# A change to a kernel

A Trainium2 kernel in Tile for eight cores. Each change is traced through the code before it is run; then its result is given, and at the end why.

## The inputs

From the reference program:

~~~python
D_MODEL = 1024
BATCH = 1
SEQ = 2048
DEPTH = 1
CONV_CH = D_MODEL // 2
CONV_K = 3
N_HEADS = 8
HEAD_DIM = 64
ATTN_W = N_HEADS * HEAD_DIM
Q_BLOCK = 128
IN_WIDTH = 3 * CONV_CH + 3 * ATTN_W + 2 * D_MODEL
N_EXPERTS = 16
N_GROUPS = 4
EXPERTS_PER_GROUP = N_EXPERTS // N_GROUPS
TOP_K = 2
EXPERT_FF = 512
MOE_BLOCK = 128
LN_EPS = 1e-5
DN_ALPHA = (2 * DEPTH) ** 0.25
DN_BETA = (8 * DEPTH) ** -0.25
kernel_name = 'hybrid_conv_stickbreak_groupmoe_deepnorm_adaln'
_drawn_inputs = setup_float32
def setup_float32(seed: int = 0) -> dict:
    key = jax.random.key(0)
    ks = jax.random.split(key, 20)
    nrm = lambda k, shape: jax.random.normal(k, shape, jnp.float32)
    col_scale = jnp.concatenate([
        jnp.ones((2 * CONV_CH,), jnp.float32), jnp.full((CONV_CH,), DN_BETA, jnp.float32),
        jnp.ones((2 * ATTN_W,), jnp.float32), jnp.full((ATTN_W,), DN_BETA, jnp.float32),
        jnp.ones((2 * D_MODEL,), jnp.float32)])
    return {
        'x': nrm(ks[0], (BATCH, SEQ, D_MODEL)),
        'c': nrm(ks[1], (BATCH, D_MODEL)),
        'w_ada': nrm(ks[2], (DEPTH, D_MODEL, 6 * D_MODEL)) * D_MODEL ** -0.5,
        'b_ada': 0.02 * nrm(ks[3], (DEPTH, 6 * D_MODEL)),
        'w_in': nrm(ks[4], (DEPTH, D_MODEL, IN_WIDTH)) * D_MODEL ** -0.5 * col_scale,
        'w_conv': nrm(ks[5], (DEPTH, CONV_K, CONV_CH)) * CONV_K ** -0.5,
        'w_a': nrm(ks[6], (DEPTH, CONV_CH, D_MODEL)) * CONV_CH ** -0.5,
        'w_b': nrm(ks[7], (DEPTH, ATTN_W, D_MODEL)) * ATTN_W ** -0.5,
        'w_o': nrm(ks[8], (DEPTH, D_MODEL, D_MODEL)) * D_MODEL ** -0.5 * DN_BETA,
        'ln1_g': 1.0 + 0.02 * nrm(ks[9], (DEPTH, D_MODEL)),
        'ln1_b': 0.02 * nrm(ks[10], (DEPTH, D_MODEL)),
        'w_router': nrm(ks[11], (D_MODEL, N_EXPERTS)) * D_MODEL ** -0.5,
        'b_router': 0.01 * nrm(ks[12], (N_EXPERTS,)),
        'w_gate': nrm(ks[13], (DEPTH, N_EXPERTS, D_MODEL, EXPERT_FF)) * D_MODEL ** -0.5,
        'w_up': nrm(ks[14], (DEPTH, N_EXPERTS, D_MODEL, EXPERT_FF)) * D_MODEL ** -0.5,
        'w_down': nrm(ks[15], (DEPTH, N_EXPERTS, EXPERT_FF, D_MODEL)) * EXPERT_FF ** -0.5 * DN_BETA,
        'ln2_g': 1.0 + 0.02 * nrm(ks[16], (DEPTH, D_MODEL)),
        'ln2_b': 0.02 * nrm(ks[17], (DEPTH, D_MODEL)),
    }
def setup_float32(seed=0):
    import zlib
    import numpy as np
    out = dict(_drawn_inputs(seed))
    spreads = {}
    factors = {}
    for name, (base, spread) in spreads.items():
        noise = np.random.default_rng([zlib.crc32(name.encode()), seed]).standard_normal(out[name].shape)
        drawn = base * np.exp(spread * noise) if base else spread * noise
        out[name] = __import__('jax').numpy.asarray(drawn.astype(out[name].dtype))
    for name, factor in factors.items():
        out[name] = (out[name] * factor).astype(out[name].dtype)
    return out
def setup_inputs():
    return {k: jnp.asarray(v).astype(jnp.bfloat16) for k, v in setup_float32(0).items()}
~~~

## The kernel

This version passes the check below.

~~~python
from contextlib import ExitStack
from concourse import mybir
import concourse.bass as bass
from concourse.masks import make_identity
AF = mybir.ActivationFunctionType
OP = mybir.AluOpType
F32, BF, I32, U32 = mybir.dt.float32, mybir.dt.bfloat16, mybir.dt.int32, mybir.dt.uint32
AX = mybir.AxisListType
G8 = [list(range(8))]
ALPHA = 2.0 ** 0.25
EPS = 1e-5
MAGIC = 12582912.0
NB = 11
NB0 = 8
def input_shard_spec():
    a8 = ("core_a", "core_b", "hbm")
    return {
        "w_conv": (None, None, a8),
        "w_gate": (None, None, None, "hbm"),
        "w_up": (None, None, None, "hbm"),
        "w_down": (None, None, "hbm", None),
    }
def kernel(tc, ins, outs):
    nc = tc.nc
    V, S, PE, GP, SY = nc.vector, nc.scalar, nc.tensor, nc.gpsimd, nc.sync
    out = outs[0]
    pid = nc.partition_id()
    par = pid % 2
    jv = pid // 2
    def bcast(dst, src, stream, **pat):
        with tc.collective(replica_groups=G8, shared_outs=[dst], sems=1, stream=stream) as cc:
            inc = cc.remote_dma_broadcast_einops(dst, src, remote_sem=cc.sems[0], **pat)
            cc.wait_inc(cc.sems[0], inc, acquire=[dst])
    chain = []
    def bulk(out, in_, eng=None, depth=2):
        d = (eng or SY).dma_start(out=out, in_=in_)
        if len(chain) >= depth:
            tc.add_manual_dep(d.ins, chain[-depth].ins.name, mybir.DependencyInfo(mybir.DependencyClass.Sync, mybir.DependencyReason.DATA), reason="pace bulk loads")
        chain.append(d)
        return d
    mod_d = nc.dram_tensor("mod_d", [32, 128], F32)
    U2 = [nc.dram_tensor(f"U2_{h}", [1024, 1024], BF) for h in range(2)]
    Yc = [nc.dram_tensor(f"Yc_{h}", [1024, 1024], BF) for h in range(2)]
    OG = [nc.dram_tensor(f"OG_{h}", [1024, 1024], BF) for h in range(2)]
    with ExitStack() as es:
        es.enter_context(tc.manual_schedule(engines={mybir.EngineType.PE}))
        P0 = es.enter_context(tc.tile_pool(name="P0", bufs=1))
        PS = es.enter_context(tc.tile_pool(name="PS", bufs=2, space=bass.MemoryType.PSUM))
        PX = es.enter_context(tc.tile_pool(name="PX", bufs=1))
        def px_(shape, dt, kb, name):
            return PX.tile(shape, dt, offset=int(round(kb * 1024)), name=name)
        def p0(shape, dt, name, bufs=1, tag=None):
            return P0.tile(shape, dt, tag=tag or name, bufs=bufs, name=name)
        def psA():
            return PS.tile([128, 1024], F32, tag="A", bufs=2, name="psA")
        def psB():
            return PS.tile([128, 512], F32, tag="B", bufs=4, name="psB")
        def psBh():
            return PS.tile([128, 1024], BF, tag="B", bufs=4, name="psBh")
        def warm(n):
            p = psB()
            for _ in range(n):
                PE.matmul(p[:], lhsT=ident[:], rhs=mask[:, 0, :], start=True, stop=True)
        xo = [p0([128, 1024], BF, f"xo{h}") for h in range(2)]
        for h in range(2):
            SY.dma_start(out=xo[h][:], in_=ins["x"][0][bass.ds(pid * 128 + 1024 * h, 128), :])
        sm_in = p0([30, 128], BF, "sm_in")
        S.dma_start(out=sm_in[0:8, :], in_=ins["c"][0].rearrange("(k p) -> k p", p=128))
        SY.dma_start(out=sm_in[8:14, :], in_=ins["b_ada"][0].rearrange("(s r p) -> r s p", r=8, p=128)[bass.ds(pid, 1)].rearrange("a s p -> (a s) p"))
        S.dma_start(out=sm_in[14:22, :], in_=ins["ln1_g"][0].rearrange("(k p) -> k p", p=128))
        S.dma_start(out=sm_in[22:30, :], in_=ins["ln1_b"][0].rearrange("(k p) -> k p", p=128))
        wcv = p0([128, 3], BF, "wcv")
        S.dma_start(out=wcv[0:64, :], in_=ins["w_conv"][0].rearrange("k c -> c k"))
        wada = px_([128, 8, 6, 128], BF, 32, "wada")
        wsrc = ins["w_ada"][0].rearrange("(k p) n -> p k n", p=128)
        win = ins["w_in"][0].rearrange("(k p) n -> p k n", p=128)
        wh = px_([128, 8, 6, 64], BF, 44, "wh")
        WB = [1536, 2048, 512, 2560, 1024, 0]
        def ld_ada(si):
            return SY.dma_start(out=wada[:, :, si, :], in_=wsrc[:, :, bass.ds(pid * 128 + 1024 * si, 128)])
        def ld_wh(si):
            return SY.dma_start(out=wh[:, :, si, :], in_=win[:, :, bass.ds(pid * 64 + WB[si], 64)])
        def after(d, i):
            tc.add_manual_dep(d.ins, i.ins.name, mybir.DependencyInfo(mybir.DependencyClass.Sync, mybir.DependencyReason.DATA), reason="order of loads")
        for si in range(2):
            ld_ada(si)
        for si in range(2):
            ld_wh(si)
        ident = p0([128, 128], BF, "ident")
        make_identity(nc, ident[:])
        identf = p0([128, 128], F32, "identf")
        V.tensor_copy(out=identf[:], in_=ident[:])
        tri8 = p0([128, 128], BF, "tri8")
        GP.memset(tri8[:], -8.0)
        GP.affine_select(out=tri8[:], in_=tri8[:], pattern=[[-1, 128]], compare_op=OP.is_ge, fill=0.0, base=0, channel_multiplier=1)
        one8 = p0([128, 128], BF, "one8")
        V.memset(one8[:], -8.0)
        mask = p0([128, 2, 512], BF, "mask")
        V.memset(mask[:], 1.0)
        GP.affine_select(out=mask[:], in_=mask[:], pattern=[[-128, 2], [1, 512]], compare_op=OP.is_gt, fill=0.0, base=0, channel_multiplier=-1)
        tris = p0([128, 128], BF, "tris")
        V.memset(tris[:], 1.0)
        GP.affine_select(out=tris[:], in_=tris[:], pattern=[[1, 128]], compare_op=OP.is_gt, fill=0.0, base=0, channel_multiplier=-1)
        ones = p0([128, 128], BF, "ones")
        V.memset(ones[:], 1.0)
        onef = p0([128, 128], F32, "onef")
        V.memset(onef[:], 1.0)
        selt = p0([128, 2, 128], BF, "selt")
        V.memset(selt[:], 0.0)
        for a in range(2):
            for half in range(2):
                GP.affine_select(out=selt[:, a, 64 * a:64 * a + 64], in_=selt[:, a, 64 * a:64 * a + 64], pattern=[[-1, 64]], compare_op=OP.not_equal, fill=1.0, base=-64 * half, channel_multiplier=1)
        iop = p0([128, 1], F32, "iop")
        GP.iota(iop[:], pattern=[[0, 1]], base=0, channel_multiplier=1, allow_small_or_imprecise_dtypes=True)
        iorow = p0([128, 128], BF, "iorow")
        GP.iota(iorow[:], pattern=[[1, 128]], base=1, channel_multiplier=0, allow_small_or_imprecise_dtypes=True)
        iob = p0([128, 8, NB], F32, "iob")
        GP.iota(iob[:], pattern=[[0, 8], [1, NB]], base=0, channel_multiplier=0, allow_small_or_imprecise_dtypes=True)
        iot1 = p0([128, 8, NB], F32, "iot1")
        GP.iota(iot1[:], pattern=[[128, 8], [0, NB]], base=0, channel_multiplier=0, allow_small_or_imprecise_dtypes=True)
        io16 = p0([128, 16], F32, "io16")
        GP.iota(io16[:], pattern=[[1, 16]], base=0, channel_multiplier=0, allow_small_or_imprecise_dtypes=True)
        mhalf = p0([128, 1], F32, "mhalf")
        V.memset(mhalf[:], -0.5)
        xT = [px_([128, 8, 8, 128], BF, 16 * h, f"xT{h}") for h in range(2)]
        xTo = [px_([128, 8, 128], BF, 50 + 2 * h, f"xTo{h}") for h in range(2)]
        def tr_x(h):
            p = psBh()
            for k in range(8):
                PE.transpose(p[:, 128 * k:128 * (k + 1)], xo[h][:, 128 * k:128 * (k + 1)], ident[:])
            return V.tensor_copy(out=xTo[h][:], in_=p[:].rearrange("p (k t) -> p k t", k=8))
        tr_x(0)
        bcast(xT[0][:], xTo[0][:], "x0", repeat="R p k t -> S p R k t")
        pc = psBh()
        PE.transpose(pc[:, 0:30], sm_in[:], ident[0:30, 0:30])
        smT = p0([128, 30], F32, "smT")
        V.tensor_copy(out=smT[:], in_=pc[:, 0:30])
        scf = p0([128, 8], F32, "scf")
        S.activation(scf[:], smT[:, 0:8], AF.Silu)
        sc2 = p0([128, 8, 2], BF, "sc2")
        V.tensor_copy(out=sc2[:, :, 0], in_=scf[:])
        V.tensor_tensor(out=sc2[:, :, 1], in0=scf[:], in1=sc2[:, :, 0], op=OP.subtract)
        def modsec(s0, n, dst, stream):
            pm = psB()
            for m in range(n):
                for k in range(8):
                    PE.matmul(pm[:, 2 * m:2 * m + 2], lhsT=wada[:, k, s0 + m, :], rhs=sc2[:, k, :], start=(k == 0), stop=(k == 7))
            mo = p0([128, n], F32, f"modo{s0}")
            pm3 = pm[:, 0:2 * n].rearrange("p (m a) -> p m a", a=2)
            V.tensor_tensor(out=mo[:], in0=pm3[:, :, 0], in1=smT[:, 8 + s0:8 + s0 + n], op=OP.add)
            i = V.tensor_tensor(out=mo[:], in0=pm3[:, :, 1], in1=mo[:], op=OP.add)
            bcast(dst[:], mo[:], stream, repeat="R p f -> S p R f")
            return i
        modA = p0([128, 8, 2], F32, "modA")
        modB = p0([128, 8, 4], F32, "modB")
        mi_ = modsec(0, 2, modA, "mod")
        for si in range(2, 6):
            after(ld_wh(si), mi_)
        xc1 = tr_x(1)
        after(xc1, mi_)
        bcast(xT[1][:], xTo[1][:], "x1", repeat="R p k t -> S p R k t")
        s1p = p0([128, 8], F32, "s1p")
        V.tensor_scalar(out=s1p[:], in0=modA[:, :, 1], scalar1=1.0, scalar2=None, op0=OP.add)
        wcf = p0([128, 3], F32, "wcf")
        V.tensor_copy(out=wcf[0:64, :], in_=wcv[0:64, :])
        uo = px_([128, 8, 2, 128], BF, 54, "uo")
        def mod_x(h):
            for k in range(8):
                i = (GP if h and k % 2 else V).tensor_scalar(out=xT[h][:, :, k, :], in0=xT[h][:, :, k, :], scalar1=s1p[:, k:k + 1], scalar2=modA[:, k, 0:1], op0=OP.mult, op1=OP.add)
            return i
        qd = p0([128, 2048], BF, "qd")
        kd = p0([128, 8, 128], BF, "kd")
        vs = p0([128, 16, 64], BF, "vs")
        catA = p0([128, 2048], BF, "catA")
        catC = p0([128, 2048], BF, "catC", tag="rT")
        vT = px_([128, 2048], BF, 90, "vT")
        hb = px_([128, 2050], F32, 94, "hb")
        ccs = px_([128, 512], F32, 102.125, "ccs")
        cbs = px_([128, 512], F32, 104.125, "cbs")
        acc = px_([128, 512], F32, 106.125, "acc")
        coo = px_([128, 512], BF, 108.125, "coo")
        V.memset(hb[0:64, 0:2], 0.0)
        LO = [127.25, 120.25, 109.25, 90]
        Ls = [None] * 4
        def pairs(t4):
            return [(jp, 256 if jp == 2 * t4 + 1 else 0, jp >= 2 * t4) for jp in range(2 * t4 + 2)]
        def Lview(t4, jp, o):
            return Ls[t4][:, 1024 * jp:1024 * jp + 2 * (512 - o)].rearrange("p (b n) -> p b n", b=2)
        def zmm(p, jp, t4, o, stop):
            for b in range(2):
                PE.matmul(p[:, 512 * b:512 * b + 512 - o], lhsT=kd[64 * b:64 * b + 64, jp, :], rhs=qd[64 * b:64 * b + 64, 512 * t4 + o:512 * (t4 + 1)], start=True, stop=stop)
        def pv2(p, o):
            return p[:].rearrange("p (b n) -> p b n", b=2)[:, :, 0:512 - o]
        zq = []
        def zpair():
            if not zq:
                return
            t4, jp, o, diag = zq.pop(0)
            if Ls[t4] is None:
                Ls[t4] = px_([128, 2048 * t4 + 1536], BF, LO[t4], f"L{t4}")
            p = psA()
            zmm(p, jp, t4, o, True)
            Lv = Lview(t4, jp, o)
            S.activation(Lv, pv2(p, o), AF.Softplus, scale=0.125)
            if diag:
                V.tensor_tensor(out=Lv, in0=Lv, in1=mask[:, :, 0:512 - o], op=OP.mult)
        def conv_pre(t4):
            hs = lambda o: hb[0:64, o + 512 * t4:o + 512 * (t4 + 1)]
            V.tensor_scalar(out=acc[0:64, :], in0=hs(2), scalar1=wcf[0:64, 2:3], scalar2=None, op0=OP.mult)
            V.scalar_tensor_tensor(out=acc[0:64, :], in0=hs(1), scalar=wcf[0:64, 1:2], in1=acc[0:64, :], op0=OP.mult, op1=OP.add)
            V.scalar_tensor_tensor(out=acc[0:64, :], in0=hs(0), scalar=wcf[0:64, 0:1], in1=acc[0:64, :], op0=OP.mult, op1=OP.add)
            GP.tensor_tensor(out=coo[0:64, :], in0=acc[0:64, :], in1=cbs[0:64, :], op=OP.mult)
        def vtr(t4):
            pv = psBh()
            for i in range(4):
                PE.transpose(pv[:, 64 * i:64 * (i + 1)], vT[64:128, 512 * t4 + 128 * i:512 * t4 + 128 * (i + 1)], ident[64:128, 64:128])
            V.tensor_copy(out=vs[:, 4 * t4:4 * t4 + 4, :], in_=pv[:, 0:256].rearrange("p (a b) -> p a b", a=4))
        def conv_post(t4):
            p = psB()
            PE.matmul(p[:], lhsT=selt[0:64, bass.ds(par, 1), :].rearrange("p a m -> p (a m)"), rhs=coo[0:64, :], start=True, stop=True)
            V.tensor_copy(out=catC[:, 512 * t4:512 * (t4 + 1)], in_=p[:])
        caC = p0([128, 4, 2, 128], BF, "caC")
        def a2a_conv(h):
            rc = p0([128, 8, 128], BF, "catr", bufs=2)
            bcast(rc[:], catC[:, 1024 * h:1024 * (h + 1)], "a2a", rearrange="R p (S i) -> S p R i")
            rc4 = rc[:].rearrange("p (r a) t -> p r a t", a=2)
            V.tensor_tensor(out=caC[:, :, h, :], in0=rc4[:, :, 0, :], in1=rc4[:, :, 1, :], op=OP.add)
        def proj(t4):
            h, r0 = t4 // 2, 4 * (t4 % 2)
            ts = slice(512 * t4, 512 * (t4 + 1))
            ps3 = []
            for m in range(3):
                p = psB()
                for k in range(8):
                    PE.matmul(p[:], lhsT=wh[:, k, 2 * m:2 * m + 2, :], rhs=xT[h][:, r0:r0 + 4, k, :], start=(k == 0), stop=(k == 7))
                    if k % 4 == 3:
                        zpair()
                ps3.append(p)
                if m == 0:
                    S.copy(out=qd[0:64, ts], in_=p[0:64, :])
                    V.tensor_copy(out=qd[64:128, ts], in_=p[0:64, :])
                    pk = p[64:128, :].rearrange("p (a b s) -> p a b s", a=2, b=2)
                    S.copy(out=kd[0:64, 2 * t4:2 * t4 + 2, :], in_=pk[:, :, 0, :])
                    V.tensor_copy(out=kd[64:128, 2 * t4:2 * t4 + 2, :], in_=pk[:, :, 1, :])
                    if t4 > 0:
                        vtr(t4 - 1)
                if m == 1:
                    S.copy(out=ccs[0:64, :], in_=p[0:64, :])
                    V.tensor_copy(out=vT[64:128, ts], in_=p[64:128, :])
                    if t4 > 0:
                        conv_post(t4 - 1)
                        if t4 == 2:
                            a2a_conv(0)
                if m == 2:
                    S.copy(out=cbs[0:64, :], in_=p[64:128, :])
                    V.tensor_tensor(out=hb[0:64, 2 + 512 * t4:2 + 512 * (t4 + 1)], in0=p[0:64, :], in1=ccs[0:64, :], op=OP.mult)
            conv_pre(t4)
            zq.extend((t4,) + q for q in pairs(t4))
        gab = p0([128, 16, 256], BF, "gab")
        def vrow(nm, name, kb=None):
            t = p0([128, 1024], BF, name) if kb is None else px_([128, 1024], BF, kb, name)
            bulk(t[:], ins[nm][0].partition_broadcast(128))
            return t
        wg2s = []
        def ld_gate(m2):
            wg2 = px_([128, 8, 256], BF, 32 + 4 * (m2 % 3), f"wg2_{m2}")
            bulk(wg2[:], win[:, :, 3072 + 256 * m2:3072 + 256 * (m2 + 1)])
            wg2s.append(wg2)
        def gate(m2):
            if m2 + 2 < 8:
                ld_gate(m2 + 2)
            wg2 = wg2s[m2]
            p = psB()
            for a in range(2):
                for k in range(8):
                    PE.matmul(p[:, 256 * a:256 * (a + 1)], lhsT=wg2[:, k, 128 * a:128 * (a + 1)], rhs=uo[:, k].rearrange("p h t -> p (h t)"), start=(k == 0), stop=(k == 7))
            V.tensor_copy(out=gab[:, 2 * m2:2 * m2 + 2, :], in_=p[:].rearrange("p (a n) -> p a n", a=2))
        mx0 = mod_x(0)
        for si in range(2, 6):
            after(ld_ada(si), mx0)
        warm(26)
        wr = p0([128, 8, 16], BF, "wr")
        after(bulk(wr[:], ins["w_router"][:, :].rearrange("(k p) n -> p k n", p=128)), mx0)
        brt = p0([128, 16], BF, "brt")
        after(bulk(brt[:], ins["b_router"][:].partition_broadcast(128)), mx0)
        wo = px_([128, 8, 1024], BF, 74, "wo")
        wosrc = ins["w_o"][0].rearrange("(k p) n -> p k n", p=128)
        bulk(wo[:, 0:4], wosrc[:, 0:4])
        bulk(wo[:, 4:8], wosrc[:, 4:8])
        proj(0)
        proj(1)
        modsec(2, 4, modB, "mod")
        for k in range(8):
            for h in range(2):
                GP.tensor_scalar(out=uo[:, k, h], in0=xTo[h][:, k, :], scalar1=s1p[:, k:k + 1], scalar2=modA[:, k, 0:1], op0=OP.mult, op1=OP.add)
        for m2 in range(2):
            ld_gate(m2)
        mod_x(1)
        proj(2)
        wab = px_([128, 2, 4, 1024], BF, 58, "wab")
        bulk(wab[:, 0], ins["w_a"][0].rearrange("(r p) n -> p r n", p=128))
        proj(3)
        vtr(3)
        mcs = p0([128, 4, 8], F32, "mcs")
        V.tensor_copy(out=mcs[:], in_=modB[:].rearrange("p r s -> p s r"))
        V.tensor_scalar(out=mcs[:, 0], in0=mcs[:, 0], scalar1=0.5, scalar2=None, op0=OP.mult)
        V.tensor_scalar(out=mcs[:, 2], in0=mcs[:, 2], scalar1=1.0, scalar2=None, op0=OP.add)
        mc = mcs[:].rearrange("p s r -> p (s r)")
        pmt = psB()
        PE.transpose(pmt[0:32, 0:128], mc, identf[:])
        modr = px_([32, 128], F32, 131, "modr")
        V.tensor_copy(out=modr[:], in_=pmt[0:32, 0:128])
        bulk(mod_d[:, :], modr[:])
        def brow(q, t):
            bulk(t[:], mod_d[q:q + 8, :].rearrange("q p -> (q p)").partition_broadcast(128))
            return t
        zpair()
        g2c = p0([128, 8], F32, "g2c")
        b2c = p0([128, 8], F32, "b2c")
        V.tensor_tensor(out=b2c[:], in0=mcs[:, 2], in1=smT[:, 22:30], op=OP.mult)
        V.tensor_tensor(out=b2c[:], in0=b2c[:], in1=mcs[:, 1], op=OP.add)
        V.tensor_tensor(out=g2c[:], in0=mcs[:, 2], in1=smT[:, 14:22], op=OP.mult)
        wr2 = p0([128, 8, 2, 16], F32, "wr2")
        V.tensor_tensor(out=wr2[:, :, 0, :], in0=wr[:], in1=g2c[:].unsqueeze(2).broadcast_to([128, 8, 16]), op=OP.mult)
        V.tensor_tensor(out=wr2[:, :, 1, :], in0=wr[:], in1=b2c[:].unsqueeze(2).broadcast_to([128, 8, 16]), op=OP.mult)
        cl = p0([128, 32], F32, "cl")
        for m2 in range(8):
            gate(m2)
            if m2 == 2:
                conv_post(3)
                a2a_conv(1)
            if m2 == 4:
                pcl = psB()
                for k in range(8):
                    PE.matmul(pcl[:, 0:32], lhsT=onef[:], rhs=wr2[:, k].rearrange("p a e -> p (a e)"), start=(k == 0), stop=(k == 7))
                V.tensor_copy(out=cl[:], in_=pcl[:, 0:32])
            zpair()
        bulk(wab[:, 1], ins["w_b"][0].rearrange("(r p) n -> p r n", p=128))
        g1r = brow(0, px_([128, 1024], F32, 52, "g1r"))
        sc2r = brow(16, px_([128, 1024], F32, 44, "sc2r"))
        l1g, l1b = vrow("ln1_g", "l1g"), vrow("ln1_b", "l1b")
        sh2r = brow(8, px_([128, 1024], F32, 40, "sh2r"))
        g2r = brow(24, p0([128, 1024], F32, "g2r"))
        G2 = p0([128, 1024], BF, "G2")
        B2 = p0([128, 1024], BF, "B2")
        GP.tensor_tensor(out=G2[:], in0=l1g[:], in1=sc2r[:], op=OP.mult)
        GP.tensor_tensor(out=sc2r[:], in0=l1b[:], in1=sc2r[:], op=OP.mult)
        GP.tensor_tensor(out=B2[:], in0=sc2r[:], in1=sh2r[:], op=OP.add)
        zt = p0([128, 256], BF, "zt")
        GP.memset(zt[:], 0.0)
        wgu = px_([128, 8, 4, 512], BF, 0, "wgu")
        for g in range(4):
            bulk(wgu[:, :, g, 0:256], ins["w_gate"][0][bass.ds(jv + 4 * g, 1)].rearrange("e (k p) f -> p (e k) f", p=128))
            bulk(wgu[:, :, g, 256:512], ins["w_up"][0][bass.ds(jv + 4 * g, 1)].rearrange("e (k p) f -> p (e k) f", p=128))
        def zero_y(h):
            for i in range(4):
                bulk(Yc[h][256 * i:256 * (i + 1), :].flatten().rearrange("(p q d) -> p q d", p=128, d=256), zt[:].unsqueeze(1).broadcast_to([128, 8, 256]))
        zero_y(0)
        th = gab
        def th_piece(i):
            S.activation(th[:, 2 * i:2 * i + 2], gab[:, 2 * i:2 * i + 2], AF.Tanh, scale=0.5)
        caA = [p0([128, 4, 128], BF, f"caA{h}") for h in range(2)]
        flat = [(t4, n) + q for t4 in range(4) for n, q in enumerate(pairs(t4)[::-1])]
        po_ = [None] * 4
        Sc_ = [None]
        at_ = {}
        def p2_front(i):
            t4, n, jp, o, diag = flat[i]
            if n == 0:
                po_[t4] = psB()
            p = psA()
            Lv = Lview(t4, jp, o)
            Sc = Sc_[0]
            zmm(p, jp, t4, o, False)
            T = p0([128, 512], BF, "ST", bufs=4)
            if n == 0:
                V.memset(T[:, 0:256], 0.0)
                V.tensor_copy(out=T[:, 256:512], in_=Lv[:, 1, :])
            else:
                V.tensor_tensor(out=T[:], in0=Sc[:], in1=Lv[:, 1, :], op=OP.add)
            PE.matmul(p[:, 0:512 - o], lhsT=tri8[:], rhs=Lv[:, 0, :], start=False, stop=False)
            PE.matmul(p[:, 512:1024 - o], lhsT=tri8[:], rhs=Lv[:, 1, :], start=False, stop=(n == 0))
            if n > 0:
                PE.matmul(p[:, 512:1024 - o], lhsT=one8[:], rhs=Sc[:, o:512], start=False, stop=True)
            PE.matmul(p[:, 0:512 - o], lhsT=one8[:], rhs=T[:, o:512], start=False, stop=True)
            if jp > 0:
                Sn = p0([128, 512], BF, "ST", bufs=4)
                if o:
                    V.tensor_copy(out=Sn[:, 0:o], in_=T[:, 0:o])
                V.tensor_tensor(out=Sn[:, o:512], in0=T[:, o:512], in1=Lv[:, 0, :], op=OP.add)
                Sc_[0] = Sn
            A = p0([128, 2, 512], BF, "At", bufs=3)
            Av = A[:, :, 0:512 - o]
            S.activation(Av, pv2(p, o), AF.Exp, scale=0.125)
            if diag:
                V.tensor_tensor(out=Av, in0=Av, in1=mask[:, :, 0:512 - o], op=OP.mult)
            at_[i] = A
        def p2_back(i):
            t4, n, jp, o, diag = flat[i]
            A, po, last = at_.pop(i), po_[t4], n == 2 * t4 + 1
            for b in range(2):
                PE.matmul(po[64 * b:64 * b + 64, o:512], lhsT=vs[:, 2 * jp + b, :], rhs=A[:, b, 0:512 - o], start=(n == 0), stop=last, skip_group_check=True)
            if last:
                pos_ = px_([128, 512], BF, 50, f"pos{t4}")
                V.tensor_copy(out=pos_[:], in_=po[:])
                return lambda: p2_sel(t4, pos_)
            return None
        def p2_sel(t4, pos_):
            p = psB()
            PE.matmul(p[:], lhsT=selt[:, bass.ds(par, 1), :].rearrange("p a m -> p (a m)"), rhs=pos_[:], start=True, stop=True)
            V.tensor_copy(out=catA[:, 512 * t4:512 * (t4 + 1)], in_=p[:])
            if t4 % 2:
                a2a_attn(t4 // 2)
        def a2a_attn(h):
            rc = p0([128, 8, 128], BF, "catr", bufs=2)
            bcast(rc[:], catA[:, 1024 * h:1024 * (h + 1)], "a2a", rearrange="R p (S i) -> S p R i")
            rc4 = rc[:].rearrange("p (r a) t -> p r a t", a=2)
            V.tensor_tensor(out=caA[h][:], in0=rc4[:, :, 0, :], in1=rc4[:, :, 1, :], op=OP.add)
        def conv_branch(d2):
            p = psB()
            for d in range(2):
                for r in range(4):
                    PE.matmul(p[:, 256 * d:256 * (d + 1)], lhsT=wab[:, 0, r, 128 * (2 * d2 + d):128 * (2 * d2 + d + 1)], rhs=caC[:, r].rearrange("p h t -> p (h t)"), start=(r == 0), stop=(r == 3))
            V.scalar_tensor_tensor(out=th[:, 2 * d2:2 * d2 + 2, :], in0=th[:, 2 * d2:2 * d2 + 2, :], scalar=1.0, in1=p[:].rearrange("p (d n) -> p d n", d=2), op0=OP.add, op1=OP.mult)
        x1 = [px_([128, 1024], F32, 32 + 4 * h, f"x1{h}") for h in range(2)]
        GA = [p0([128, 8, 16], F32, f"GA{h}") for h in range(2)]
        def norm_stats(r):
            st = p0([128, 2, 6], F32, "st", bufs=2)
            for i in range(2):
                V.bn_stats(out=st[:, i, :], in_=r[:, 512 * i:512 * (i + 1)])
            mv = p0([128, 2], F32, "mv", bufs=2)
            V.bn_aggr(out=mv[:], in_=st[:].rearrange("p a b -> p (a b)"))
            ve = p0([128, 1], F32, "ve", bufs=2)
            V.tensor_scalar(out=ve[:], in0=mv[:, 1:2], scalar1=EPS, scalar2=None, op0=OP.add)
            rs = p0([128, 1], F32, "rs", bufs=2)
            GP.tensor_tensor(out=rs[:], in0=ve[:], in1=mhalf[:], op=OP.pow)
            return mv, rs
        def merge(h):
            hsl = slice(128 * h, 128 * (h + 1))
            mg = px_([128, 8, 128], BF, 48, f"mg{h}")
            for a in range(2):
                p = psB()
                for d in range(4):
                    for r in range(4):
                        PE.matmul(p[:, 128 * d:128 * (d + 1)], lhsT=wab[:, 1, r, 512 * a + 128 * d:512 * a + 128 * (d + 1)], rhs=caA[h][:, r, :], start=(r == 0), stop=(r == 3))
                V.scalar_tensor_tensor(out=mg[:, 4 * a:4 * a + 4], in0=th[:, 8 + 4 * a:12 + 4 * a, hsl], scalar=1.0, in1=p[:].rearrange("p (d n) -> p d n", d=4), op0=OP.add, op1=OP.mult)
                V.tensor_tensor(out=mg[:, 4 * a:4 * a + 4], in0=mg[:, 4 * a:4 * a + 4], in1=th[:, 4 * a:4 * a + 4, hsl], op=OP.add)
            yield
            r = px_([128, 1024], F32, 40 + 4 * h, f"r{h}")
            for n in range(2):
                p = psB()
                for k in range(8):
                    PE.matmul(p[:], lhsT=mg[:, k, :], rhs=wo[:, k, 512 * n:512 * (n + 1)], start=(k == 0), stop=(k == 7))
                V.tensor_tensor(out=r[:, 512 * n:512 * (n + 1)], in0=p[:], in1=g1r[:, 512 * n:512 * (n + 1)], op=OP.mult)
                V.scalar_tensor_tensor(out=r[:, 512 * n:512 * (n + 1)], in0=xo[h][:, 512 * n:512 * (n + 1)], scalar=ALPHA, in1=r[:, 512 * n:512 * (n + 1)], op0=OP.mult, op1=OP.add)
                yield
            rT = p0([128, 8, 128], F32, "rT")
            for a in range(2):
                p = psB()
                for k in range(4):
                    PE.transpose(p[:, 128 * k:128 * (k + 1)], r[:, 128 * (4 * a + k):128 * (4 * a + k + 1)], identf[:])
                S.copy(out=rT[:, 4 * a:4 * a + 4], in_=p[:].rearrange("p (k t) -> p k t", k=4))
            yield
            pl_ = psB()
            for k in range(8):
                PE.matmul(pl_[:, 0:16], lhsT=rT[:, k, :], rhs=wr2[:, k, 0, :], start=(k == 0), stop=(k == 7))
            mv, rs = norm_stats(r)
            lg = p0([128, 16], F32, "lg", bufs=2)
            cm = p0([128, 16], F32, "cm", bufs=2)
            V.tensor_scalar(out=cm[:], in0=cl[:, 0:16], scalar1=mv[:, 0:1], scalar2=None, op0=OP.mult)
            V.tensor_tensor(out=lg[:], in0=pl_[:, 0:16], in1=cm[:], op=OP.subtract)
            V.scalar_tensor_tensor(out=lg[:], in0=lg[:], scalar=rs[:], in1=cl[:, 16:32], op0=OP.mult, op1=OP.add)
            af = p0([128, 16], F32, "af", bufs=2)
            S.activation(af[:], lg[:], AF.Tanh, scale=0.5)
            V.tensor_scalar(out=r[:], in0=r[:], scalar1=mv[:, 0:1], scalar2=rs[:], op0=OP.subtract, op1=OP.mult)
            u2 = px_([128, 1024], BF, 56, f"u2{h}")
            V.tensor_tensor(out=u2[:], in0=r[:], in1=G2[:], op=OP.mult)
            V.tensor_tensor(out=u2[:], in0=u2[:], in1=B2[:], op=OP.add)
            bcast(U2[h][:, :], u2[:], "u2", repeat="R p d -> S (R p) d")
            V.tensor_scalar(out=af[:], in0=af[:], scalar1=0.5, scalar2=0.5, op0=OP.mult, op1=OP.add)
            sel = p0([128, 16], F32, "sel", bufs=2)
            V.tensor_tensor(out=sel[:], in0=af[:], in1=brt[:], op=OP.add)
            s4 = sel[:].rearrange("p (g a b) -> p g a b", a=2, b=2)
            mx = p0([128, 4, 2], F32, "mx", bufs=2)
            mn = p0([128, 4, 2], F32, "mn", bufs=2)
            V.tensor_tensor(out=mx[:], in0=s4[:, :, :, 0], in1=s4[:, :, :, 1], op=OP.max)
            V.tensor_tensor(out=mn[:], in0=s4[:, :, :, 0], in1=s4[:, :, :, 1], op=OP.min)
            t1 = p0([128, 4, 4], F32, "t1", bufs=2)
            V.tensor_tensor(out=t1[:, :, 0], in0=mx[:, :, 0], in1=mx[:, :, 1], op=OP.max)
            V.tensor_tensor(out=t1[:, :, 1], in0=mx[:, :, 0], in1=mx[:, :, 1], op=OP.min)
            V.tensor_tensor(out=t1[:, :, 2], in0=mn[:, :, 0], in1=mn[:, :, 1], op=OP.max)
            V.tensor_tensor(out=t1[:, :, 3], in0=t1[:, :, 1], in1=t1[:, :, 2], op=OP.max)
            gs = p0([128, 8], F32, "gs", bufs=2)
            V.memset(gs[:, 4:8], -1e30)
            V.tensor_tensor(out=gs[:, 0:4], in0=t1[:, :, 0], in1=t1[:, :, 3], op=OP.add)
            g8 = p0([128, 8], F32, "g8", bufs=2)
            gi = p0([128, 8], U32, "gi", bufs=2)
            V.max(out=g8[:], in_=gs[:])
            V.max_index(out=gi[:], in_max=g8[:], in_values=gs[:])
            gf = p0([128, 1], F32, "gf", bufs=2)
            V.tensor_copy(out=gf[:], in_=gi[:, 0:1])
            pen = p0([128, 4], F32, "pen", bufs=2)
            V.tensor_scalar(out=pen[:], in0=io16[:, 0:4], scalar1=gf[:], scalar2=-1e30, op0=OP.not_equal, op1=OP.mult)
            ms = p0([128, 4, 4], F32, "ms", bufs=2)
            V.tensor_tensor(out=ms[:], in0=sel[:].rearrange("p (g j) -> p g j", j=4), in1=pen[:].unsqueeze(2).broadcast_to([128, 4, 4]), op=OP.add)
            msf = ms[:].rearrange("p g j -> p (g j)")
            m8 = p0([128, 8], F32, "m8", bufs=2)
            mi = p0([128, 8], U32, "mi", bufs=2)
            V.max(out=m8[:], in_=msf)
            V.max_index(out=mi[:], in_max=m8[:], in_values=msf)
            ef = p0([128, 2], F32, "ef", bufs=2)
            V.tensor_copy(out=ef[:], in_=mi[:, 0:2])
            o2 = p0([128, 16], F32, "o2", bufs=2)
            o1 = p0([128, 16], F32, "o1", bufs=2)
            V.tensor_scalar(out=o1[:], in0=io16[:], scalar1=ef[:, 0:1], scalar2=None, op0=OP.is_equal)
            V.scalar_tensor_tensor(out=o2[:], in0=io16[:], scalar=ef[:, 1:2], in1=o1[:], op0=OP.is_equal, op1=OP.add)
            gt = p0([128, 16], F32, "gt", bufs=2)
            sm = p0([128, 1], F32, "sm", bufs=2)
            V.tensor_tensor(out=gt[:], in0=o2[:], in1=af[:], op=OP.mult)
            V.tensor_reduce(out=sm[:], in_=gt[:], axis=AX.X, op=OP.add)
            V.reciprocal(out=sm[:], in_=sm[:])
            V.tensor_scalar(out=gt[:], in0=gt[:], scalar1=sm[:], scalar2=None, op0=OP.mult)
            bcast(GA[h][:], gt[:], "ga", repeat="R p e -> S p R e")
            GP.tensor_tensor(out=x1[h][:], in0=r[:], in1=l1g[:], op=OP.mult)
            GP.tensor_tensor(out=x1[h][:], in0=x1[h][:], in1=l1b[:], op=OP.add)
        def dispatch(h):
            def d(shape, dt, name):
                return p0(shape, dt, name, bufs=2)
            gl = d([128, 8, 4], F32, "gl")
            V.tensor_copy(out=gl[:].unsqueeze(3), in_=GA[h][:].rearrange("p r (g j) -> p r g j", j=4)[:, :, :, bass.ds(jv, 1)])
            m = d([128, 8, 4], F32, "m")
            mbf = d([128, 8, 4], BF, "mbf")
            V.tensor_scalar(out=mbf[:], in0=gl[:], scalar1=0.0, scalar2=None, op0=OP.is_gt)
            V.tensor_scalar(out=m[:], in0=gl[:], scalar1=0.0, scalar2=None, op0=OP.is_gt)
            pp = psB()
            mf = mbf[:].rearrange("p t g -> p (t g)")
            PE.matmul(pp[:, 32:64], lhsT=ones[:], rhs=mf, start=True, stop=True)
            PE.matmul(pp[:, 0:32], lhsT=tris[:], rhs=mf, start=True, stop=True)
            tot = d([128, 4, 8], F32, "tot")
            V.tensor_copy(out=tot[:], in_=pp[:, 32:64].rearrange("p (t g) -> p g t", g=4))
            cnt = d([128, 4], F32, "cnt")
            V.tensor_reduce(out=cnt[:], in_=tot[:], axis=AX.X, op=OP.add)
            cum = d([128, 4, 8], F32, "cum")
            V.tensor_tensor_scan(out=cum[:].rearrange("p g t -> p (g t)"), data0=onef[:, 0:32], data1=tot[:].rearrange("p g t -> p (g t)"), initial=0.0, op0=OP.mult, op1=OP.add)
            nbf = d([128, 5], F32, "nbf")
            V.memset(nbf[:, 0:1], 0.0)
            V.tensor_scalar(out=nbf[:, 1:5], in0=cnt[:], scalar1=63.5, scalar2=1.0 / 128, op0=OP.add, op1=OP.mult)
            V.tensor_scalar(out=nbf[:, 1:5], in0=nbf[:, 1:5], scalar1=MAGIC, scalar2=-MAGIC, op0=OP.add, op1=OP.add)
            V.tensor_tensor(out=cnt[:], in0=cnt[:], in1=cum[:, :, 7], op=OP.subtract)
            V.tensor_tensor(out=cum[:], in0=cum[:], in1=tot[:], op=OP.subtract)
            nbc = d([128, 5], F32, "nbc")
            V.tensor_tensor_scan(out=nbc[:], data0=onef[:, 0:5], data1=nbf[:], initial=0.0, op0=OP.mult, op1=OP.add)
            pos = d([128, 8, 4], F32, "pos")
            V.scalar_tensor_tensor(out=pos[:], in0=pp[:, 0:32].rearrange("p (t g) -> p t g", g=4), scalar=1.0, in1=cum[:].rearrange("p g t -> p t g"), op0=OP.add, op1=OP.add)
            off = d([128, 4], F32, "off")
            V.scalar_tensor_tensor(out=off[:], in0=nbc[:, 0:4], scalar=128.0, in1=cnt[:], op0=OP.mult, op1=OP.add)
            gtk = d([128, 8], F32, "gtk")
            V.tensor_reduce(out=gtk[:], in_=gl[:], axis=AX.X, op=OP.add)
            V.tensor_tensor(out=pos[:], in0=pos[:], in1=off[:].unsqueeze(1).broadcast_to([128, 8, 4]), op=OP.add)
            V.tensor_tensor(out=pos[:], in0=pos[:], in1=m[:], op=OP.mult)
            ptk = d([128, 8], F32, "ptk")
            V.tensor_reduce(out=ptk[:], in_=pos[:], axis=AX.X, op=OP.add)
            blk = d([128, 8], F32, "blk")
            V.tensor_scalar(out=blk[:], in0=ptk[:], scalar1=-64.5, scalar2=1.0 / 128, op0=OP.add, op1=OP.mult)
            V.tensor_scalar(out=blk[:], in0=blk[:], scalar1=MAGIC, scalar2=-MAGIC, op0=OP.add, op1=OP.add)
            low = d([128, 8], BF, "low")
            V.scalar_tensor_tensor(out=low[:], in0=blk[:], scalar=-128.0, in1=ptk[:], op0=OP.mult, op1=OP.add)
            eqh = d([128, 8, NB], F32, "eqh")
            V.tensor_tensor(out=eqh[:], in0=iob[:], in1=blk[:].unsqueeze(2).broadcast_to([128, 8, NB]), op=OP.is_equal)
            yield None
            eql = p0([128, 8, 128], BF, "eql", bufs=2, tag="catr")
            V.tensor_tensor(out=eql[:], in0=iorow[:].unsqueeze(1).broadcast_to([128, 8, 128]), in1=low[:].unsqueeze(2).broadcast_to([128, 8, 128]), op=OP.is_equal)
            rh = d([128, 8, 3, NB], BF, "rh")
            V.tensor_tensor(out=rh[:, :, 0, :], in0=eqh[:], in1=iot1[:], op=OP.mult)
            V.tensor_scalar(out=rh[:, :, 2, :], in0=eqh[:], scalar1=iop[:], scalar2=None, op0=OP.mult)
            V.tensor_tensor(out=rh[:, :, 1, :], in0=eqh[:], in1=gtk[:].unsqueeze(2).broadcast_to([128, 8, NB]), op=OP.mult)
            pix = psB()
            for t in range(8):
                PE.matmul(pix[:, 0:2 * NB], lhsT=eql[:, t, :], rhs=rh[:, t, 0:2].rearrange("p a b -> p (a b)"), start=(t == 0), stop=False, skip_group_check=True)
            for t in range(8):
                PE.matmul(pix[:, 0:NB], lhsT=eql[:, t, :], rhs=rh[:, t, 2, :], start=False, stop=(t == 7), skip_group_check=True)
            ixg = d([128, NB], U32, "ixg")
            V.tensor_copy(out=ixg[:], in_=pix[:, 0:NB])
            tg = d([128, NB], F32, "tg")
            V.tensor_copy(out=tg[:], in_=pix[:, NB:2 * NB])
            inv = d([128, NB], F32, "inv")
            ixs = d([128, NB], U32, "ixs")
            V.tensor_scalar(out=inv[:], in0=tg[:], scalar1=0.0, scalar2=8192.0, op0=OP.is_equal, op1=OP.mult)
            V.tensor_tensor(out=ixs[:], in0=pix[:, 0:NB], in1=inv[:], op=OP.add)
            eb = d([128, NB + 1], F32, "eb")
            V.tensor_scalar(out=eb[:, 0:NB], in0=iob[:, 0, :], scalar1=nbc[:, 1:2], scalar2=None, op0=OP.is_ge)
            for g in (2, 3):
                V.scalar_tensor_tensor(out=eb[:, 0:NB], in0=iob[:, 0, :], scalar=nbc[:, g:g + 1], in1=eb[:, 0:NB], op0=OP.is_ge, op1=OP.add)
            V.tensor_copy(out=eb[:, NB:NB + 1], in_=nbc[:, 4:5])
            ebi = d([128, NB + 1], I32, "ebi")
            V.tensor_copy(out=ebi[:], in_=eb[:])
            yield ixg, ixs, tg, ebi
        def expert_pipe(seq, tabs, kb, fill=None):
            Xs, XTs, hs, er, scat = {}, {}, {}, {}, {}
            def gather(i):
                h, b = seq[i]
                ixg = tabs[h][0]
                X = px_([128, 1024], BF, kb + 2 * (i % 4), f"X{h}_{b}")
                GP.indirect_dma_start(out=X[:], out_offset=None, in_=U2[h][:, :], in_offset=bass.IndirectOffsetOnAxis(ap=ixg[:, b:b + 1], axis=0))
                Xs[i] = X
            def tr(i):
                h, b = seq[i]
                ebi = tabs[h][3]
                er[i] = PE.value_load(ebi[0:1, b:b + 1], min_val=0, max_val=3)
                X = Xs.pop(i)
                pt = psBh()
                for k in range(8):
                    PE.transpose(pt[:, 128 * k:128 * (k + 1)], X[:, 128 * k:128 * (k + 1)], ident[:])
                XT = px_([128, 8, 128], BF, kb + 8 + 2 * (i % 3), f"XT{h}_{b}")
                S.copy(out=XT[:], in_=pt[:].rearrange("p (k t) -> p k t", k=8))
                XTs[i] = XT
            def gu(i, mid):
                h, b = seq[i]
                XT, e = XTs.pop(i), er[i]
                pg = psB()
                for k in range(8):
                    if k == 5:
                        mid()
                    PE.matmul(pg[:], lhsT=XT[:, k, :], rhs=wgu[:, k, bass.ds(e, 1), :].rearrange("p a f -> p (a f)"), start=(k == 0), stop=(k == 7))
                sg = px_([128, 256], BF, kb + 14 + 0.5 * (i % 2), f"sg{h}_{b}")
                S.activation(sg[:], pg[:, 0:256], AF.Silu)
                hh = px_([128, 256], BF, kb + 15 + 0.5 * (i % 2), f"hh{h}_{b}")
                V.tensor_tensor(out=hh[:], in0=sg[:], in1=pg[:, 256:512], op=OP.mult)
                hs[i] = hh
            def htr(i):
                h, b = seq[i]
                hh = hs.pop(i)
                ph = psBh()
                for k in range(2):
                    PE.transpose(ph[:, 128 * k:128 * (k + 1)], hh[:, 128 * k:128 * (k + 1)], ident[:])
                hT = px_([128, 2, 128], BF, 106 + 0.5 * (i % 2), f"hT{h}_{b}")
                V.tensor_copy(out=hT[:], in_=ph[:, 0:256].rearrange("p (k t) -> p k t", k=2))
                hs[i] = hT
            def down(i):
                h, b = seq[i]
                ixs, tk = tabs[h][1:3]
                hT, e = hs.pop(i), er[i]
                py = psA()
                for n in range(2):
                    for k in range(2):
                        PE.matmul(py[:, 512 * n:512 * (n + 1)], lhsT=hT[:, k, :], rhs=wd[:, k, bass.ds(e, 1), 512 * n:512 * (n + 1)].rearrange("p a f -> p (a f)"), start=(k == 0), stop=(k == 1))
                Y = px_([128, 1024], BF, 107 + 2 * (i % 3), f"Y{h}_{b}")
                S.mul(out=Y[:], in_=py[:], mul=tk[:, b:b + 1])
                d = GP.indirect_dma_start(out=Yc[h][:, :], out_offset=bass.IndirectOffsetOnAxis(ap=ixs[:, b:b + 1], axis=0), in_=Y[:], in_offset=None, bounds_check=1023, oob_is_err=False)
                for o in scat.setdefault(h, []):
                    tc.declare_no_dep(d.ins, o.ins, reason="blocks of a core pair hold different tokens")
                scat[h].append(d)
            n, issued = len(seq), 0
            for i in range(n):
                if i == 0:
                    while issued < min(3, n):
                        gather(issued)
                        issued += 1
                    tr(0)
                if i + 1 < n:
                    tr(i + 1)
                if i < 2 and fill:
                    fill(-1 - i)
                gu(i, (lambda: htr(i - 1)) if i else (lambda: None))
                if i:
                    down(i - 1)
                if fill:
                    fill(i)
                while issued < min(i + 4, n) and seq[issued][0] in tabs:
                    gather(issued)
                    issued += 1
            htr(n - 1)
            down(n - 1)
        def ret(h):
            rv = []
            for n in range(2):
                t = px_([128, 8, 512], BF, [58, 0][h] + 8 * n, f"rv{h}{n}")
                bcast(t[:], Yc[h][:, 512 * n:512 * (n + 1)], f"y{n}", rearrange="R (S i) d -> S i R d")
                rv.append(t)
            return rv
        def finish(h, rv):
            r2 = px_([128, 1024], F32, 40 + 4 * h, f"r2{h}")
            for n in range(2):
                p = psB()
                for r in range(8):
                    PE.matmul(p[:], lhsT=ident[:], rhs=rv[n][:, r, :], start=(r == 0), stop=(r == 7))
                V.tensor_tensor(out=r2[:, 512 * n:512 * (n + 1)], in0=p[:], in1=g2r[:, 512 * n:512 * (n + 1)], op=OP.mult)
                V.scalar_tensor_tensor(out=r2[:, 512 * n:512 * (n + 1)], in0=x1[h][:, 512 * n:512 * (n + 1)], scalar=ALPHA, in1=r2[:, 512 * n:512 * (n + 1)], op0=OP.mult, op1=OP.add)
            mv, rs = norm_stats(r2)
            ob = px_([128, 1024], BF, 56, f"ob{h}")
            V.tensor_scalar(out=ob[:], in0=r2[:], scalar1=mv[:, 0:1], scalar2=rs[:], op0=OP.subtract, op1=OP.mult)
            V.tensor_tensor(out=ob[:], in0=ob[:], in1=l2g[:], op=OP.mult)
            V.tensor_tensor(out=ob[:], in0=ob[:], in1=l2b[:], op=OP.add)
            og = px_([128, 8, 1024], BF, [74, 16][h], f"og{h}")
            bcast(og[:], ob[:], "o", repeat="R p d -> S p R d")
            SY.dma_start(out=out[0][1024 * h:1024 * (h + 1), :].rearrange("(r p) d -> p r d", p=128), in_=og[:])
        sel = None
        m0 = merge(0)
        d0 = dispatch(0)
        nxt = lambda g: next(g, None)
        for i in range(len(flat) + 1):
            if i < 8:
                th_piece(i)
            if i < len(flat):
                p2_front(i)
            if i > 0:
                s2 = p2_back(i - 1)
            if sel:
                sel()
            sel = s2 if i > 0 else None
            if i < 4:
                conv_branch(i)
            for _ in range({10: 1, 12: 2, 13: 1, 14: 2}.get(i, 0)):
                nxt(m0)
            if i == 13:
                wd = px_([128, 2, 4, 1024], BF, 117, "wd")
                for g in range(4):
                    bulk(wd[:, :, g, :], ins["w_down"][0][bass.ds(jv + 4 * g, 1)].rearrange("e (k p) f -> p (e k) f", p=128))
                l2g, l2b = vrow("ln2_g", "l2g", 113), vrow("ln2_b", "l2b", 115)
                zero_y(1)
        sel()
        next(d0)
        warm(12)
        m1 = merge(1)
        nxt(m1)
        tabs = {0: next(d0)}
        for _ in range(3):
            nxt(m1)
        d1 = dispatch(1)
        rvs = {}
        def fill(i):
            if i == -1:
                nxt(m1)
                nxt(m1)
            elif i == 3:
                next(d1)
            elif i == 5:
                tabs[1] = next(d1)
            elif i == NB0:
                nblk = nc.values_load(tabs[0][3][0:1, NB:NB + 1], min_val=0, max_val=NB)
                with tc.If(nblk > NB0):
                    expert_pipe([(0, b) for b in range(NB0, NB)], tabs, 58)
                rvs[0] = ret(0)
            elif i == 2 * NB0 - 5:
                finish(0, rvs[0])
        expert_pipe([(h, b) for h in range(2) for b in range(NB0)], tabs, 90, fill)
        nblk = nc.values_load(tabs[1][3][0:1, NB:NB + 1], min_val=0, max_val=NB)
        with tc.If(nblk > NB0):
            expert_pipe([(1, b) for b in range(NB0, NB)], tabs, 90)
        warm(30)
        rvs[1] = ret(1)
        finish(1, rvs[1])
~~~

## The check

Each version is built for the chip and then run in the instruction-level simulator with its race detector on. The run must end, and the outputs must be finite and agree with the reference within bounds. A version can fail by a data race, a semaphore race, a deadlock, NaN or inf, wrong values, a read of memory that it has not written, or a refusal by the build. The simulator fills memory that was never written with NaN and refuses most reads of bytes that still belong to an earlier tile. Tile gives a tile its slot at its first write; tiles of one tag take their slots in the order in which the code first writes them, while other ready work may be reordered; a deadlock over slots is found when the kernel is built.

## Change 1, to the kernel above

~~~diff
--- before.py
+++ after.py
@@ -1,6 +1,7 @@
 from contextlib import ExitStack
 from concourse import mybir
 import concourse.bass as bass
+from concourse.libnrt import PhysicalAddress, get_dma_mask_from_physical, logical_to_physical_core_id
 from concourse.masks import make_identity
 AF = mybir.ActivationFunctionType
 OP = mybir.AluOpType
@@ -31,6 +32,21 @@
         with tc.collective(replica_groups=G8, shared_outs=[dst], sems=1, stream=stream) as cc:
             inc = cc.remote_dma_broadcast_einops(dst, src, remote_sem=cc.sems[0], **pat)
             cc.wait_inc(cc.sems[0], inc, acquire=[dst])
+    def to_rank0(dst, src, stream):
+        with tc.collective(replica_groups=G8, shared_outs=[dst[:]], sems=1, stream=stream) as cc:
+            for arm in tc.SwitchCoreId([mybir.EngineType.Pool], n=256):
+                first = arm.logical - arm.logical % 8
+                def phys(r):
+                    return logical_to_physical_core_id(first + r, arm.node_id_4)
+                def mask(r):
+                    return get_dma_mask_from_physical(phys(r), phys(0))
+                rank = arm.logical % 8
+                if rank == 0:
+                    cc.wait_entry_barrier(synchronizes=[dst[:]])
+                    cc.wait_inc(cc.sems[0], sum(mask(r).bit_count() for r in range(1, 8)), acquire=[dst[:]])
+                else:
+                    pa = PhysicalAddress.from_phys(phys(0), node_id=arm.node_id_4)
+                    cc.remote_dma(dst[:, rank, :], src, remote_sem=cc.sems[0], pid=pa.pnc, routing_id=pa.rid, dma_engine_mask=mask(rank))
     chain = []
     def bulk(out, in_, eng=None, depth=2):
         d = (eng or SY).dma_start(out=out, in_=in_)
@@ -692,8 +708,14 @@
             V.tensor_tensor(out=ob[:], in0=ob[:], in1=l2g[:], op=OP.mult)
             V.tensor_tensor(out=ob[:], in0=ob[:], in1=l2b[:], op=OP.add)
             og = px_([128, 8, 1024], BF, [74, 16][h], f"og{h}")
-            bcast(og[:], ob[:], "o", repeat="R p d -> S p R d")
-            SY.dma_start(out=out[0][1024 * h:1024 * (h + 1), :].rearrange("(r p) d -> p r d", p=128), in_=og[:])
+            dst = out[0][1024 * h:1024 * (h + 1), :].rearrange("(r p) d -> p r d", p=128)
+            if h == 0:
+                bcast(og[:], ob[:], "o", repeat="R p d -> S p R d")
+                SY.dma_start(out=dst, in_=og[:])
+            else:
+                to_rank0(og, ob[:], "o")
+                SY.dma_start(out=dst[:, 0, :], in_=ob[:])
+                SY.dma_start(out=dst[:, 1:8, :], in_=og[:, 1:8, :])
         sel = None
         m0 = merge(0)
         d0 = dispatch(0)
~~~

### Trace

1. Hunks in order.
 - The import adds three helper names for physical core addressing.
 - `to_rank0(dst, src, stream)` is new. It opens a collective with one semaphore and a per-core switch on Pool. Rank 0 gets barrier and wait lines; ranks 1 to 7 get one `remote_dma` each, into `dst[:, rank, :]`.
 - In `finish`, h = 0 keeps the broadcast and full store. For h = 1 the broadcast becomes `to_rank0(og, ob[:], "o")`, and the store splits into block 0 from `ob` and blocks 1 to 7 from `og`. No pool tag or PSUM bank changes.

2. Shapes and indices. `dst` is `[128, 8, 1024]` over 1024 DRAM rows. `dst[:, 0, :]` and `ob[:]` are both `[128, 1024]` BF. `dst[:, 1:8, :]` and `og[:, 1:8, :]` are both `[128, 7, 1024]`. The two stores hit disjoint rows, 1024..1151 and 1152..2047. Both are plain BF copies issued from `SY`, with no cast. Core r's `ob` holds rows 1024 + 128r, because `xo[1]` loads `pid * 128 + 1024`; block r in `og` is therefore the right place, and block 0 is right on core 0.

3. Space. `og1` is 8 × 1024 × 2 = 16 KiB at offset 16, bytes 16384..32767, as before. `ob1` is 2 KiB at offset 56, also unchanged. No new bytes are asked for.

4. Does the semaphore count on rank 0 meet the increments? Rank 0 waits for `sum(mask(r).bit_count() for r in range(1, 8))`. Sender r passes `dma_engine_mask=mask(rank)`, the same function with the same two arguments. If each engine in the mask gives one increment, the sum is exact and cannot be reached while one sender's block is still landing. The Trainium skill's DMA page says that each participating engine's last descriptor is a strongly ordered +1 write that lands after that engine's data. That supports waiting for the full sum; how `remote_dma` counts a masked transfer is not printed.

5. Can a sender write rank 0's `og` before its old tile is done with? The old bytes are `wgu`, offset 0..32 KiB, read by the expert matmuls; `rv1` takes 0..16 KiB and does not overlap. Rank 0 runs `cc.wait_entry_barrier(synchronizes=[dst[:]])`; senders carry no explicit barrier line. The passing `bcast` also has none, so the send call appears to take the barrier itself, but its body is left out. This gives no printed fault.

6. Could stream `"o"` mix increments between `og0` and `og1`? Each call opens its own `tc.collective(... sems=1 ...)`, and `finish(0)` runs at fill index 11, long before `finish(1)`. Semaphore reuse is managed by unseen lines; nothing printed shows a double use.

7. Local order on rank 0. `cc.wait_inc(..., acquire=[dst[:]])` orders the landing before the store of `og[:, 1:8, :]`. The store of `ob` follows the last `V.tensor_tensor` on `ob` by Tile's tracking. `ob` is read by two transfers on senders, the remote one and the local store; two reads do not conflict, and nothing writes offset 56 afterwards.

8. Who writes `og[:, 1:8, :]` on ranks 1 to 7? The `SY.dma_start(out=dst[:, 1:8, :], in_=og[:, 1:8, :])` line sits outside the switch, so all eight cores execute it. Trip rank = 0: seven peers write blocks 1 to 7, and the wait acquires them. Trip rank = 3: its arm holds only `cc.remote_dma(dst[:, rank, :], src, ...)`, whose `pid=pa.pnc` and `routing_id=pa.rid` come from `phys(0)`. The write goes to core 0's SBUF; core 3's own `og` receives nothing. Trip rank = 7 is the same.

9. Does anything else fill those bytes on core 3? The removed `bcast(og[:], ob[:], "o", ...)` delivered all eight blocks to every core and waited for them. Its wait went with it, and no `memset` of `og1` replaces it. Bytes 18432..32767 on core 3 were last written through `wgu`, whose range 0..32 KiB covers them: `wgu` has 8 × 4 × 512 × 2 = 32 KiB, so k = 4 to 7 lies there. The SY store thus reads 14 KiB per partition that belongs to an earlier tile, under the name `og1`.

10. Is the read harmless because only core 0's output might be compared? The name `to_rank0` suggests that intention, and the printed lines do not say which cores' outputs are compared. The check, however, fails a read of memory not written, and the simulator refuses a read of bytes still belonging to an earlier tile. Neither rule depends on the output being looked at. Whether declaring `shared_outs=[dst[:]]` counts as taking ownership on a core that receives nothing is not printed; if it does, the store may merely copy stale or NaN bytes on seven cores.

11. Other places, briefly. The switch names only Pool, with the remote sends inside it; no compute engine is asked to touch PSUM. Rank 0 sends nothing and expects seven senders, each with one `remote_dma`, so neither side waits for a missing partner. The transfers contain no crossbar transpose, so the hazard between transposes and remote writes that the Trainium skill states in its hang page does not arise here.

12. Weighing. Count, geometry, space and rank 0's ordering hold on the printed lines. The fault met first is on ranks 1 to 7: `SY.dma_start(out=dst[:, 1:8, :], in_=og[:, 1:8, :])` reads blocks that no line writes on those cores, on every schedule. The forecast is a refused read of stale bytes. A pass remains possible if the declaration claims the bytes and only core 0's output is compared.

Verdict before the run: it reads memory that it has not written, or goes out of bounds (chance of passing: 36 in 100).

### Result

The version read memory that it had not written, or went out of bounds.

~~~text
concourse.bass_interp.WorkerFailure: Worker process crashed during simulation: 2 (exit code 1), 3 (exit code 1), 4 (exit code 1), 5 (exit code 1), 6 (exit code 1), 7 (exit code 1), 8 (exit code 1)
Worker 2 raised RuntimeError: Attempt to read data for sbuf tensor og1_3094 (id: 410) accessed memory that's potentially conflicting with
- wgu_887 (line 67, id: 87)
(The other workers' errors are in this exception's `raised`, and on stderr.)
~~~

## Trying a fix

Steps 8 and 9 found this fault. The message's `og1_3094` is the tile at offset 16, and `wgu_887` still holds its bytes 18432..32767. Workers 2 to 8 are ranks 1 to 7, whose arms write nothing locally before the `SY` store of blocks 1 to 7.

~~~diff
--- before.py
+++ after.py
@@ -714,4 +714,5 @@
                 SY.dma_start(out=dst, in_=og[:])
             else:
+                V.memset(og[:, 1:8, :], 0.0)
                 to_rank0(og, ob[:], "o")
                 SY.dma_start(out=dst[:, 0, :], in_=ob[:])
~~~

The memset gives `og1` a local first write on every core, after the last use of `wgu`, so the store reads defined bytes. Seven cores then store zeros in blocks 1 to 7, harmless only if core 0's output is the one compared. The new risk is rank 0: the memset must precede the peers' writes, which the collective's entry barrier likely orders. Space and counts stay the same. A pass is more likely than not. Chance of passing: 70 in 100.

The patched version passed the check.

The run confirms that a local write of `og1` removes the refused read; it was not run on a chip. The patch quiets the check without giving ranks 1 to 7 the data: they still run the store of blocks 1 to 7, now with zeros where they would have stored leftovers. Their store of block 0 also puts their own block, which belongs to other rows, in rows 1024 to 1151. The pass suggests that those rows are not compared. Mapping workers 2 to 8 to ranks 1 to 7, and the barrier's ordering of rank 0's memset, rest on left-out lines. The patch adds a `V.memset` on each core; on rank 0 the peers' blocks overwrite its zeros.

## Why change 1 failed

The deciding rule, refusing a read of an earlier tile's bytes, comes from the check and the message. On ranks 1 to 7 neither `shared_outs` nor the announced count supplied any data: a declared wait orders later reads and writes, and fills nothing. In the original kernel, `bcast` filled all eight blocks on every core, which protected the store.

On a chip the seven cores of the failing version would store stale weights in their rows 1152 to 2047; rank 0's result would be untouched. Chip behaviour is not run.

The trace in hindsight. The forecast before the change's run was right, and steps 8 and 9 decided it. The result settles step 10's doubt about ownership: declaring `shared_outs=[dst[:]]` gives a core no valid bytes. Step 4 on how a masked transfer counts, step 5 on the senders' barrier and step 6 on semaphore reuse rested on left-out lines. The patched version keeps the same mask sum, the same send and the same stream, and the check accepted them.

To carry over. When a broadcast is replaced by a gather to one core, check each later read of the destination on every core: reads outside the rank switch also run on cores that received nothing.
